# A change to a kernel

A Trainium2 kernel in raw Bass. Each change is traced through the code before it is run; then its result is given, and at the end why.

## The inputs

From the reference program:

~~~python
D_MODEL = 2048
BATCH = 1
SEQ = 256
DEPTH = 2
CHUNK = 64
N_MIXERS = 2
N_ATTN_LAYERS = (DEPTH + 1) // 2
N_SGU_LAYERS = DEPTH // 2
HEAD_DIM = 64
N_HEADS = D_MODEL // HEAD_DIM
N_KV_HEADS = 4
GROUP = N_HEADS // N_KV_HEADS
Q_WIDTH = N_HEADS * HEAD_DIM
KV_WIDTH = N_KV_HEADS * HEAD_DIM
QKV_WIDTH = Q_WIDTH + 2 * KV_WIDTH
WINDOW = 128
WINDOW_CHUNKS = WINDOW // CHUNK
BAND = WINDOW_CHUNKS * CHUNK
ROT_DIM = HEAD_DIM // 4
ROPE_THETA = 500000.0
NEG_INF = -1e30
SGU_BLOCK = 128
SGU_WIDTH = D_MODEL
SGU_GROUPS = 8
SGU_GROUP_DIM = SGU_WIDTH // SGU_GROUPS
D_FF = 4 * D_MODEL
NORM_EPS = 1e-6
POS_OFFSET_MAX = 65536
kernel_name = "hybrid_swa_sink_gmlp_trunk"
_drawn_inputs = setup_inputs
def setup_inputs(seed: int = 0) -> dict:
    key = jax.random.key(seed)
    ks = jax.random.split(key, 16)
    f32 = jnp.float32
    x = jax.random.normal(ks[0], (BATCH, SEQ, D_MODEL), f32)
    offsets = jax.random.randint(ks[1], (BATCH, 1), 0, POS_OFFSET_MAX, dtype=jnp.int32)
    positions = offsets + jnp.arange(SEQ, dtype=jnp.int32)[None, :]
    norm_gains = 1.0 + 0.05 * jax.random.normal(ks[2], (DEPTH, 4, D_MODEL), f32)
    attn_w_qkv = jax.random.normal(ks[3], (N_ATTN_LAYERS, D_MODEL, QKV_WIDTH), f32) * D_MODEL ** -0.5
    attn_w_o = jax.random.normal(ks[4], (N_ATTN_LAYERS, Q_WIDTH, D_MODEL), f32) * Q_WIDTH ** -0.5
    attn_sinks = jax.random.normal(ks[5], (N_ATTN_LAYERS, N_HEADS), f32)
    sgu_w_in = jax.random.normal(ks[6], (N_SGU_LAYERS, D_MODEL, 2 * SGU_WIDTH), f32) * D_MODEL ** -0.5
    sgu_ln_g = 1.0 + 0.05 * jax.random.normal(ks[7], (N_SGU_LAYERS, SGU_WIDTH), f32)
    sgu_ln_b = 0.02 * jax.random.normal(ks[8], (N_SGU_LAYERS, SGU_WIDTH), f32)
    sgu_w_s = jax.random.normal(ks[9], (N_SGU_LAYERS, SGU_GROUPS, SGU_BLOCK, SGU_BLOCK), f32) * SGU_BLOCK ** -0.5
    sgu_b_s = 0.1 * jax.random.normal(ks[10], (N_SGU_LAYERS, SGU_GROUPS, SGU_BLOCK), f32)
    sgu_w_out = jax.random.normal(ks[11], (N_SGU_LAYERS, SGU_WIDTH, D_MODEL), f32) * SGU_WIDTH ** -0.5
    mlp_w_up = jax.random.normal(ks[12], (DEPTH, D_MODEL, D_FF), f32) * D_MODEL ** -0.5
    mlp_w_down = jax.random.normal(ks[13], (DEPTH, D_FF, D_MODEL), f32) * D_FF ** -0.5
    return {"x": x, "positions": positions, "norm_gains": norm_gains,
            "attn_w_qkv": attn_w_qkv, "attn_w_o": attn_w_o, "attn_sinks": attn_sinks,
            "sgu_w_in": sgu_w_in, "sgu_ln_g": sgu_ln_g, "sgu_ln_b": sgu_ln_b,
            "sgu_w_s": sgu_w_s, "sgu_b_s": sgu_b_s, "sgu_w_out": sgu_w_out,
            "mlp_w_up": mlp_w_up, "mlp_w_down": mlp_w_down}
def setup_inputs(seed=0):
    import zlib
    import numpy as np
    out = dict(_drawn_inputs(seed))
    spreads = {}
    factors = {'attn_sinks': 6.809, 'sgu_ln_b': 5.769}
    for name, (base, spread) in spreads.items():
        noise = np.random.default_rng([zlib.crc32(name.encode()), seed]).standard_normal(out[name].shape)
        drawn = base * np.exp(spread * noise) if base else spread * noise
        out[name] = __import__('jax').numpy.asarray(drawn.astype(out[name].dtype))
    for name, factor in factors.items():
        out[name] = (out[name] * factor).astype(out[name].dtype)
    return out
~~~

## The kernel

This version passes the check below. Parts that the changes do not touch are left out, as marked.

~~~python
import math
from contextlib import ExitStack, contextmanager
import numpy as np
import concourse.bass as bass
from concourse import mybir
F32 = mybir.dt.float32
F32R = mybir.dt.float32r
I32 = mybir.dt.int32
ALU = mybir.AluOpType
ACT = mybir.ActivationFunctionType
AX_X = mybir.AxisListType.X
P = 128
SEQ = 256
TOK = SEQ // P
D = 2048
KB = D // P
COL = 512
NB = D // COL
SLAB_KB = 2
SLAB = SLAB_KB * COL
RAW_SLOTS = 4
SLOTS = 8
LEAD = 3
PAIRS = KB // SLAB_KB // 2
# ... lines 25 to 29 left out
ROT = HD // 4
HALF = ROT // 2
THETA = 500000.0
SG = 8
SGD = D // SG
EPS = 1e-6
SCALE = 1.0 / math.sqrt(HD)
# ... lines 37 to 42 stand in the diff
B_V = B_MLP0 + 2 * NB * QUARTERS
B_U, B_OUT = B_V + NB, B_V + 2 * NB
B_MLP1 = B_V + 3 * NB
BLOCKS = B_MLP1 + 2 * NB * QUARTERS
T_MLP0 = UNITS
T_V = T_MLP0
T_U = T_V + UNITS
# ... lines 50 to 52 left out
PI_2 = float(np.float32(math.floor((TWO_PI - PI_1) * 2.0 ** 19) / 2.0 ** 19))
PI_3 = float(np.float32(TWO_PI - PI_1 - PI_2))
ROUNDER = 1.5 * 2.0 ** 23
PI_MAX = float(np.nextafter(np.float32(math.pi), np.float32(0)))
class Chain:
    def __init__(self, eng, sem):
        self.eng, self.sem, self.n = eng, sem, 0
    def link(self, ins):
        self.n = self.n + 1
        ins.then_inc(self.sem, 1)
        self.eng.wait_ge(self.sem, self.n)
    @contextmanager
    def loop(self, start, end, links):
        before = self.n
        with self.eng.Fori(start, end) as i:
# ... lines 68 to 74 stand in the diff
        def sb(name, shape, dt=F32):
            return ctx.enter_context(nc.sbuf_tensor(name, shape, dt))
        def bank(name):
            return ctx.enter_context(nc.psum_tensor(name, [P, COL], F32))
        def sem(name):
            return ctx.enter_context(nc.semaphore(name))
        h = sb("h", [P, TOK, D])
        y = sb("y", [P, TOK, D])
        a_hi = sb("a_hi", [P, KB, SEQ], F32R)
        a_lo = sb("a_lo", [P, KB, SEQ], F32R)
        b_hi = sb("b_hi", [P, KB, SEQ], F32R)
        b_lo = sb("b_lo", [P, KB, SEQ], F32R)
        w_raw = sb("w_raw", [P, RAW_SLOTS, SLAB])
        w_hi = sb("w_hi", [P, SLOTS, SLAB], F32R)
        w_lo = sb("w_lo", [P, SLOTS, SLAB], F32R)
        gain = sb("gain", [P, D])
# ... lines 91 to 97 stand in the diff
        pre_ssq = sb("pre_ssq", [P, 2, TOK])
        sum_sq = sb("sum_sq", [P, TOK])
        mean_sq = sb("mean_sq", [P, TOK])
        root = sb("root", [P, TOK])
        r_in = sb("r_in", [P, TOK])
        r_out = sb("r_out", [P, TOK])
        pos_i = sb("pos_i", [P, TOK], I32)
# ... lines 105 to 115 left out
        sink_arg = sb("sink_arg", [P, 2, PAIRED])
        sink_exp = sb("sink_exp", [P, 2, PAIRED])
        p_sum = sb("p_sum", [P, 2, PAIRED])
        den = sb("den", [P, 2, PAIRED])
        r_den = sb("r_den", [P, 2, PAIRED])
        stats = sb("stats", [P, TOK, NB, 6])
# ... lines 122 to 127 stand in the diff
        k_cur = yf[:, 3072:3072 + SEQ]
        probs = [buf[:, 0:1024].rearrange("p (b n) -> p b n", b=2) for buf in (work, gain)]
        pT = [buf.rearrange("p (b n) -> p b n", b=2) for buf in (yf[:, 0:1024], work[:, 1024:2048])]
        v_band = work[:, 2048:2816].rearrange("p (v n) -> p v n", v=3)
        v_cur = work[:, 2816:3008].rearrange("p (v n) -> p v n", v=3)
        s_first = y[:, :, 0:COL]
        sT = work[:, 0:4 * SEQ].rearrange("p (k n) -> p k n", k=4)
        lnb = work[:, 0:D]
        wsT = work[:, D:D + SG * P].rearrange("p (g n) -> p g n", g=SG)
        acc = [bank("acc0"), bank("acc1")]
        tb = [bank("t0"), bank("t1")]
        scores = ctx.enter_context(nc.psum_tensor("scores", [P, 2, COL], F32))
        sc = [scores[:, 0, :], scores[:, 1, :]]
        ob = [bank("o0"), bank("o1")]
        sums_of = [acc, sc]
# ... lines 143 to 150 stand in the diff
        part_lo = sem("part_lo")
        pos_landed = sem("pos_landed")
        sinks_landed = sem("sinks_landed")
        ws_landed = sem("ws_landed")
        bs_landed = sem("bs_landed")
        row_landed = [sem(f"row_landed{i}") for i in range(6)]
        slab_landed = [sem(f"slab_landed{i}") for i in range(RAW_SLOTS)]
# ... lines 158 to 160 left out
        hi_made = sem("hi_made")
        lo_made = sem("lo_made")
        slab_used = sem("slab_used")
# ... lines 164 to 210 left out
        def product_done(eng, blk, t):
            if t == 0:
                eng.wait_ge(half_done, blk + 1)
            else:
                eng.wait_ge(slab_used, (blk + 1) * (2 * PAIRS))
# ... lines 216 to 220 left out
            return up_index(0, QUARTERS, j)
        def keys(c):
            return (CHUNK, 0) if c == 0 else (2 * CHUNK, (c - 1) * CHUNK)
        def slab_ahead(blk, i):
            i = i + 2 * LEAD
            return (blk, i) if i < 2 * PAIRS else (blk + 1, i - 2 * PAIRS)
# ... lines 227 to 234 stand in the diff
                sp.dma_start(h[:, t, f], x[0].rearrange("(t p) n -> p t n", p=P)[:, t, f]).then_inc(h_landed[n], 16)
            def load_block(blk, w, col, kb0=0, slabs=range(2 * PAIRS)):
                rows = w.rearrange("(k p) n -> p k n", p=P)
                for i in slabs:
                    at_least(sp, lo_made, blk * (2 * PAIRS) + (i + 1 - RAW_SLOTS))
                    src = rows[:, bass.ds(kb0 + i * SLAB_KB, SLAB_KB), bass.ds(col, COL)]
                    sp.dma_start(w_raw[:, i % RAW_SLOTS, :].rearrange("p (k n) -> p k n", k=SLAB_KB), src
                                 ).then_inc(slab_landed[i % RAW_SLOTS], 16)
            def load_mlp(base, layer):
                for q0, q1 in ((0, 1), (1, QUARTERS)):
                    with sp.Fori(q0, q1) as q:
                        with sp.Fori(0, NB) as j:
# ... lines 247 to 266 stand in the diff
                load_block(j + B_WO, w_o[0], j * COL)
            load_mlp(B_MLP0, 0)
            with sp.Fori(0, NB) as j:
                load_block(j + B_V, w_in[0], j * COL + D)
            with sp.Fori(0, NB) as j:
                load_block(j + B_U, w_in[0], j * COL)
            with sp.Fori(0, NB) as j:
                load_block(j + B_OUT, w_out[0], j * COL)
            load_mlp(B_MLP1, 1)
            for n in range(UNITS):
                t, c = n // NB, n % NB
                f = slice(c * COL, (c + 1) * COL)
                sp.wait_ge(out_ready, n + 1)
                sp.dma_start(out[0, t * P:(t + 1) * P, f], h[:, t, f]).then_inc(out_stored, 16)
            sp.wait_ge(out_stored, 16 * UNITS)
        @block.gpsimd
        def _(pool):
# ... lines 284 to 287 left out
            for i in range(HALF):
                f = float(np.float32(THETA) ** np.float32(-2.0 * i / ROT))
# ... lines 290 to 293 left out
            load_row(0, gain[:, :], gains[0, 1])
            pool.dma_start(bs_cols[:, :], b_s_cols).then_inc(bs_landed, 16)
            pool.wait_ge(y_scaled, 2 * NB)
            load_row(1, gain[:, :], gains[0, 3])
            nc.gpsimd.memset(wsT[CHUNK:P, :, 0:CHUNK], 0.0).then_inc(ws_masked, 1)
            pool.dma_start(wsT[0:CHUNK, :, :], w_s_turned[0:CHUNK]).then_inc(ws_landed, 16)
            pool.dma_start(wsT[CHUNK:P, :, CHUNK:P], w_s_turned[CHUNK:P, :, CHUNK:P]).then_inc(ws_landed, 16)
            pool.wait_ge(b_ready, up_index(0, QUARTERS, 0))
            load_row(3, lnb, ln_b[0])
# ... lines 303 to 305 left out
            load_row(2, gain[:, :], ln_g[0])
            pool.wait_ge(normed, 2 * NB)
            load_row(4, gain[:, :], gains[1, 1])
            pool.wait_ge(y_scaled, 6 * NB)
            load_row(5, gain[:, :], gains[1, 3])
        @block.tensor
        def _(pe):
            def multiply_slab(blk, act_hi, act_lo, i, t, bank=acc, back=2, parts=range(SLAB_KB)):
                if i == 0 and not (isinstance(blk, int) and blk <= B_Q):
                    pe.wait_ge(acc_free, blk * 2 + (t + 1 - 2 * back))
                if t == 0 and parts[-1] == SLAB_KB - 1:
                    pe.wait_ge(lo_made, blk * (2 * PAIRS) + (i + 1))
                for k in parts:
                    kb = i * SLAB_KB + k
                    tok = slice(t * P, (t + 1) * P)
                    col = slice(k * COL, (k + 1) * COL)
                    w1, w2 = w_hi[:, i % SLOTS, col], w_lo[:, i % SLOTS, col]
                    nc.tensor.matmul(bank[t][:, :], lhsT=act_hi[:, kb, tok], rhs=w1, start=(kb == 0), stop=False)
                    nc.tensor.matmul(bank[t][:, :], lhsT=act_hi[:, kb, tok], rhs=w2, start=False, stop=False)
                    last = nc.tensor.matmul(bank[t][:, :], lhsT=act_lo[:, kb, tok], rhs=w1,
                                            start=False, stop=(kb == KB - 1))
                if t == 1:
                    last.then_inc(slab_used, 1)
                elif i == 2 * PAIRS - 1:
                    last.then_inc(half_done, 1)
            def multiply(blk, x_hi, x_lo, pair, t, between=None, j=0, back=2):
                multiply_slab(blk, x_hi, x_lo, 2 * pair, t, sums_of[j % 2], back)
                if between:
                    between()
                multiply_slab(blk, x_hi, x_lo, 2 * pair + 1, t, sums_of[j % 2], back)
# ... lines 336 to 343 left out
            def last_block(blk, use0=None):
# ... lines 345 to 347 left out
                for t in range(TOK):
                    for i in range(4, 8):
                        if t == 1 and i == 7 and use0 is not None:
                            transpose_unit(0, use0)
                        multiply_slab(blk, b_hi, b_lo, i, t, sums_of[(NB - 1) % 2])
                if use0 is not None:
                    transpose_unit(1, use0)
            def idle_products(count):
                zeros = b_hi[:, 0:2, :].rearrange("p k n -> p (k n)")
# ... lines 357 to 378 stand in the diff
                for step, (t, i) in enumerate(order):
                    pe.wait_ge(t_lo, (use0 + UNIT.index((i // 2, t))) * 4 + (i % 2 + 1) * SLAB_KB)
                    multiply_slab(blk, a_hi, a_lo, i, t)
                    if step in units:
                        transpose_unit(units[step], use0)
                h_base[0] += UNITS
            h_base = [0]
            def plain_block(blk, x_hi, x_lo, hooks=None, between=None, j=0, back=2):
                for pair in range(PAIRS):
                    for half in range(TOK):
                        multiply(blk, x_hi, x_lo, pair, half, (between or {}).get((pair, half)), j, back)
                        for step in (hooks or {}).get((pair, half), ()):
                            step()
            def first_down(blk, index):
                for pair in range(PAIRS):
# ... lines 394 to 402 left out
            def score(g, half):
# ... lines 404 to 409 left out
                for i in range(2):
                    c = 2 * half + i
                    nk, k0 = keys(c)
                    for a in range(2):
                        for e in range(2):
                            row = slice(e * HD, (e + 1) * HD)
# ... lines 416 to 446 left out
            def attend(blk, g, x_hi, x_lo, in_o=False):
# ... lines 448 to 461 left out
                plain_block(blk, x_hi, x_lo, steps, between, back=1)
            def mlp(base, layer, use0, then):
                def quarter(q, blk, first, then=None, last=False):
                    if isinstance(q, int):
                        if first:
                            first_block(blk, use0)
                        else:
                            plain_block(blk, a_hi, a_lo)
                        for j in range(1, NB):
                            plain_block(blk + j, a_hi, a_lo, j=j)
                    else:
                        with pe.Fori(0, NB // 2) as j:
                            for odd in range(2):
                                plain_block(j * 2 + (blk + odd), a_hi, a_lo, j=odd)
                    first_down(blk + NB, lambda j: b_index(layer, q, j))
                    for j in range(1, NB - 1 if last else NB):
                        plain_block(blk + (NB + j), b_hi, b_lo, j=j)
                    if last:
                        last_block(blk + 2 * NB - 1, then)
                quarter(0, base, True)
                with pe.Fori(1, QUARTERS - 1) as q:
# ... lines 483 to 489 stand in the diff
                pe.wait_ge(rotated, 1)
                for g in range(KVH):
                    last = nc.tensor.transpose(tb[t][:, g * P:(g + 1) * P], k_sb[:, t, g * P:(g + 1) * P],
                                               ident[:, :])
                last.then_inc(kt_filled, 1)
            plain_block(B_Q, a_hi, a_lo, {(1, 1): [lambda: transpose_k(0)], (2, 0): [lambda: transpose_k(1)]})
            pe.wait_ge(kt_copied, 2)
            with pe.Fori(0, KVH - 1) as g:
                attend(g + (B_Q + 1), g, a_hi, a_lo)
# ... lines 499 to 505 left out
            for j in range(1, NB):
                plain_block(j + B_V, a_hi, a_lo, j=j)
# ... lines 508 to 520 left out
            plain_block(B_U, a_hi, a_lo, {
                (1, 0): [first_gates], (2, 0): [lambda: gate(1)],
                (3, 0): [lambda: gate(2)], (3, 1): [lambda: gate(3)]})
            for j in range(1, NB):
                plain_block(j + B_U, a_hi, a_lo, j=j)
# ... lines 526 to 531 left out
        def _(act):
            def split_slab(blk, i):
                act.wait_ge(slab_landed[i % RAW_SLOTS],
                            blk * (32 * PAIRS // RAW_SLOTS) + 16 * (i // RAW_SLOTS + 1))
                at_least(act, slab_used, blk * (2 * PAIRS) + (i + 1 - SLOTS))
                nc.scalar.activation(w_hi[:, i % SLOTS, :], w_raw[:, i % RAW_SLOTS, :], ACT.Copy).then_inc(hi_made, 1)
            def split_slabs(blk, pair):
                for i in (2 * pair, 2 * pair + 1):
                    split_slab(blk, i)
            def split_next(blk, *slabs):
                for i in slabs:
                    if not (isinstance(blk, int) and blk == BLOCKS - 1 and i + 2 * LEAD >= 2 * PAIRS):
                        split_slab(*slab_ahead(blk, i))
            def split_ahead(blk, pair):
                split_next(blk, 2 * pair, 2 * pair + 1)
            def split_unit(n, use0, norm):
                pair, t = UNIT[n]
                act.wait_ge(t_filled, use0 + n + 1)
                for k in range(4):
                    kb = 4 * pair + k
                    last = nc.scalar.activation(a_hi[:, kb, t * P:(t + 1) * P], tb[n % 2][:, k * P:(k + 1) * P],
                                                ACT.Copy, scale=gain_cols[:, norm * KB + kb:norm * KB + kb + 1])
                last.then_inc(t_hi, 1)
            def turned_to_b(n, j):
                act.wait_ge(s_turned, n + 1)
                nc.scalar.activation(b_hi[:, bass.ds(j * 4, 4), :], sT, ACT.Copy).then_inc(b_hi_made, 1)
            def take_root(tok=slice(0, TOK)):
                norms[0] += 1
                act.wait_ge(norm_mean, norms[0])
                nc.scalar.activation(root[:, tok], mean_sq[:, tok], ACT.Sqrt).then_inc(norm_root, 1)
            def last_root(t, n):
                norms[0] += 1
                act.wait_ge(norm_mean, norms[0])
                act.wait_ge(y_squared, n + 2 * (NB - 1) + t + 1)
                nc.scalar.activation(root[:, t:t + 1], ssq[:, t, NB - 1:NB], ACT.Sqrt, scale=1.0 / D,
                                     bias=mean_sq[:, t:t + 1]).then_inc(norm_root, 1)
            norms = [0]
            def square_h(t, part):
                f = slice(part * D // 2, (part + 1) * D // 2)
# ... lines 571 to 610 stand in the diff
                def square(t, part):
                    act.wait_ge(h_ready, h0 + UNIT.index((2 * part + 1, t)) + 1)
                    square_h(t, part)
                split_unit(2, use0, norm)
                split_ahead(blk - 1, 3)
                split_unit(3, use0, norm)
# ... lines 617 to 627 left out
                take_root()
# ... lines 629 to 635 left out
            def read_out(blk, t, dst, func, j=0):
                product_done(act, blk, t)
                act.wait_ge(acc_free, blk * 2 + t)
                return nc.scalar.activation(dst, sums_of[j % 2][t][:, :], func, scale=r_in[:, t:t + 1])
            def square_y(blk, j, t, n):
                act.wait_ge(acc_free, blk * 2 + (t + 1))
                at_least(act, y_squared, j * TOK + (n + t))
                nc.scalar.activation(junk[:, :], y[:, t, bass.ds(j * COL, COL)], ACT.Square,
                                     accum_out=ssq[:, t, bass.ds(j, 1)]).then_inc(y_squared, 1)
            def product_to_y(base, j, n=None):
                for pair in range(PAIRS):
# ... lines 647 to 650 left out
            def last_block(blk, n, then=None):
                for pair in range(PAIRS - 1):
# ... lines 653 to 660 left out
            def mlp(base, layer, use0, n, then):
# ... lines 662 to 670 left out
                def quarter(q, blk, first, last):
                    if first:
                        first_block(blk, use0, 4 * layer + 2, lambda t: up_tile(blk, t, 0, s_first))
                        for pair in range(PAIRS):
# ... lines 675 to 677 left out
                    else:
                        for pair in range(PAIRS):
# ... lines 680 to 698 left out
                            product_to_y(blk + NB, j, n)
                        last_block(blk + 2 * NB - 1, n, then)
                    else:
                        with act.Fori(1, NB) as j:
                            product_to_y(blk + NB, j)
                quarter(0, base, True, False)
# ... lines 705 to 712 stand in the diff
                product_done(act, B_KV, t)
                once = sc[t][:, 0:256].rearrange("p (g d) -> p g d", g=KVH)
                nc.scalar.activation(k_sb[:, t, :].rearrange("p (g e d) -> p g e d", g=KVH, e=2),
                                     once.unsqueeze(2).to_broadcast([P, KVH, 2, HD]), ACT.Copy,
                                     scale=r_in[:, t:t + 1]).then_inc(qkv_evac, 1)
                nc.scalar.activation(v_band[:, 2 * t, :], sc[t][:, 256:512], ACT.Copy, scale=r_in[:, t:t + 1]
# ... lines 719 to 722 left out
            split_next(B_KV, 7)
            def q_evac(blk, t):
                read_out(blk, t, s[:, t, :], ACT.Copy).then_inc(acc_free, 1)
            split_ahead(B_Q, 0)
            split_ahead(B_Q, 1)
            for t in range(TOK):
                act.wait_ge(kt_filled, t + 1)
                nc.scalar.activation(kT[:, :, t * P:(t + 1) * P],
                                     tb[t][:, :].rearrange("p (g n) -> p g n", g=KVH), ACT.Copy
                                     ).then_inc(kt_copied, 1)
                split_next(B_Q, 4 + t)
            split_next(B_Q, 6)
            q_evac(B_Q, 0)
            q_evac(B_Q, 1)
            split_next(B_Q, 7)
            def copy_qT(g):
                act.wait_ge(qt_filled, g * 2 + 1)
                nc.scalar.activation(qT[:, 0:2, :, :].rearrange("p c h n -> p h c n"),
                                     tb[0][:, :].rearrange("p (h c n) -> p h c n", h=PAIRED, c=2), ACT.Copy
                                     ).then_inc(qt_copied_act, 1)
            def exponentials(g, half):
                act.wait_ge(max_made, g * 2 + (half + 1))
                for i in range(2):
                    nk, _ = keys(2 * half + i)
                    for m in range(PAIRED):
                        e, a = m // 2, m % 2
                        nc.scalar.activation(probs[half][:, i, m * P:m * P + nk],
                                             scores[:, e, (2 * i + a) * P:(2 * i + a) * P + nk], ACT.Exp,
                                             bias=neg_max[:, i, m:m + 1], scale=SCALE,
                                             accum_out=p_sum[:, i, m:m + 1])
                nc.scalar.activation(sink_exp[:, :, :], sink_arg[:, :, :], ACT.Exp).then_inc(exp_made, 1)
            def copy_pT(g, half):
# ... lines 755 to 758 left out
                for i in range(2):
                    nk, _ = keys(2 * half + i)
                    last = nc.scalar.activation(pT[half][0:nk, i, :], tb[i][0:nk, :], ACT.Copy)
                last.then_inc(pt_copied, 1)
            def split_o(g, half):
                act.wait_ge(o_filled, g * 2 + (half + 1))
                for i in range(2):
                    c = 2 * half + i
                    last = nc.scalar.activation(b_hi[:, bass.ds(g * PAIRED, PAIRED), c * CHUNK:(c + 1) * CHUNK],
                                                ob[half][:, i * 256:i * 256 + 256].rearrange(
                                                    "p (h n) -> p h n", h=PAIRED), ACT.Copy)
# ... lines 770 to 792 left out
            with act.Fori(0, KVH - 1) as g:
                attend(g + (B_Q + 1), g, True)
# ... lines 795 to 802 left out
            def v_tile(j, t):
                read_out(j + B_V, t, y[:, t, j * COL:(j + 1) * COL], ACT.Gelu_apprx_tanh, j).then_inc(acc_free, 1)
# ... lines 805 to 808 left out
            for j in range(1, NB):
                for pair in range(PAIRS):
# ... lines 811 to 816 left out
            take_root()
            for pair in range(1, PAIRS):
# ... lines 819 to 840 left out
        def _(dve):
# ... lines 842 to 844 left out
            def split_slab(blk, i):
                dve.wait_ge(hi_made, blk * (2 * PAIRS) + (i + 1))
                nc.vector.tensor_tensor(w_lo[:, i % SLOTS, :], w_raw[:, i % RAW_SLOTS, :],
                                        w_hi[:, i % SLOTS, :].bitcast(F32), ALU.subtract).then_inc(lo_made, 1)
            def split_slabs(blk, pair):
                for i in (2 * pair, 2 * pair + 1):
                    split_slab(blk, i)
            def split_next(blk, *slabs):
                for i in slabs:
                    if not (isinstance(blk, int) and blk == BLOCKS - 1 and i + 2 * LEAD >= 2 * PAIRS):
                        split_slab(*slab_ahead(blk, i))
            def split_ahead(blk, pair):
                split_next(blk, 2 * pair, 2 * pair + 1)
            def split_unit(n, use0, norm):
                pair, t = UNIT[n]
                dve.wait_ge(t_hi, use0 + n + 1)
                for k in range(4):
                    kb = 4 * pair + k
                    tok = slice(t * P, (t + 1) * P)
                    nc.vector.scalar_tensor_tensor(
                        out=a_lo[:, kb, tok], in0=tb[n % 2][:, k * P:(k + 1) * P],
                        scalar=gain_cols[:, norm * KB + kb:norm * KB + kb + 1],
                        in1=a_hi[:, kb, tok].bitcast(F32), op0=ALU.mult, op1=ALU.subtract).then_inc(t_lo, 1)
# ... lines 868 to 874 left out
            def turn(blk, values=s):
                dve.wait_ge(lo_made, blk * (2 * PAIRS) + 4)
# ... lines 877 to 881 left out
            def low_of_b(n, j):
                dve.wait_ge(b_hi_made, n + 1)
                at = (slice(None), bass.ds(j * 4, 4))
                nc.vector.tensor_tensor(b_lo[at], sT, b_hi[at].bitcast(F32), ALU.subtract).then_inc(b_ready, 1)
# ... lines 886 to 888 left out
            def update_h(n, done=h_ready):
                pair, t = UNIT[n]
                f = slice(pair * COL, (pair + 1) * COL)
# ... lines 892 to 895 left out
            def mean(tok=slice(0, TOK)):
                norms[0] += 1
                nc.vector.tensor_scalar(mean_sq[:, tok], sum_sq[:, tok], 1.0 / D, EPS, ALU.mult, ALU.add
                                        ).then_inc(norm_mean, 1)
            def inverse(dst, tok=slice(0, TOK)):
                dve.wait_ge(norm_root, norms[0])
                nc.vector.reciprocal(dst[:, tok], root[:, tok]).then_inc(norm_done, 1)
            def kv_block():
# ... lines 904 to 923 stand in the diff
                sums[0] += 2 * TOK
                dve.wait_ge(norm_sum, sums[0])
                link(nc.vector.tensor_tensor(sum_sq[:, :], pre_ssq[:, 0, :], pre_ssq[:, 1, :], ALU.add))
                mean()
                inverse(r_in)
                split_next(B_KV, 6)
            def first_block(blk, use0, norm):
                split_unit(2, use0, norm)
                split_ahead(blk - 1, 3)
                update_h(4)
                split_unit(3, use0, norm)
                update_h(5)
                split_unit(4, use0, norm)
                update_h(6)
                split_next(blk, 0)
# ... lines 939 to 952 left out
            def tile_to_y(blk, j, add, t):
                dst = y[:, t, bass.ds(j * COL, COL)]
# ... lines 955 to 963 left out
            def scale_y(j, t, n):
                dst = y[:, t, bass.ds(j * COL, COL)]
                dve.wait_ge(y_squared, j * TOK + (n + t + 1))
                nc.vector.tensor_tensor(dst, dst, gain[:, bass.ds(j * COL, COL)], ALU.mult).then_inc(y_scaled, 1)
            def scale_to_s(blk, t):
                dve.wait_ge(acc_free, 2 * blk + t + 1)
                nc.vector.tensor_tensor(s[:, t, :], y[:, t, D - COL:D], gain[:, D - COL:D], ALU.mult
                                        ).then_inc(y_scaled, 1)
            def product_to_y(blk0, j, add, n=None):
                for pair in range(PAIRS):
# ... lines 974 to 978 left out
            def finish_y(blk0, add, n, then=None):
# ... lines 980 to 982 left out
                for pair in range(PAIRS - 1):
# ... lines 984 to 986 left out
                nc.vector.tensor_scalar(mean_sq[:, :], sum_sq[:, :], 1.0 / D, EPS, ALU.mult, ALU.add
                                        ).then_inc(norm_mean, 2)
                for t in range(TOK):
                    tok = slice(t, t + 1)
# ... lines 991 to 1000 left out
                    inverse(r_out, tok)
# ... lines 1002 to 1007 left out
            def mlp(base, layer, use0, n, then):
# ... lines 1009 to 1011 left out
                def quarter(q, blk, first, last):
# ... lines 1013 to 1020 left out
                    else:
                        for pair in range(PAIRS):
# ... lines 1023 to 1043 left out
            def rotary_angles():
                dve.wait_ge(pos_landed, 16)
                link(nc.vector.tensor_copy(pos_f[:, :], pos_i[:, :]))
# ... lines 1047 to 1054 left out
                link(nc.vector.tensor_scalar(turns[:, :, :, :], turns[:, :, :, :], ROUNDER, None, ALU.subtract))
                for n, part in enumerate((PI_1, PI_2, PI_3)):
# ... lines 1057 to 1066 left out
            def rotate(x, tiles, heads):
# ... lines 1068 to 1075 left out
                nc.vector.tensor_tensor(t1, part[0], part[1], ALU.subtract)
# ... lines 1077 to 1079 left out
            rotate(k_sb.rearrange("p t (h d) -> p t h d", h=GROUP), slice(0, TOK), GROUP)
            split_next(B_KV, 7)
            split_ahead(B_Q, 0)
            dve.wait_ge(acc_free, 2 * B_KV + 2)
            nc.vector.tensor_copy(v_band[0:CHUNK, 1, :], v_band[CHUNK:P, 0, :])
            link(nc.vector.tensor_copy(v_band[CHUNK:P, 1, :], v_band[0:CHUNK, 2, :]))
            split_ahead(B_Q, 1)
            split_ahead(B_Q, 2)
            split_next(B_Q, 6)
            def rotate_q(blk, t):
                dve.wait_ge(acc_free, blk * 2 + (t + 1))
                rotate(s[:, t:t + 1, :].rearrange("p t (h d) -> p t h d", h=GROUP), slice(t, t + 1), GROUP)
            rotate_q(B_Q, 0)
            rotate_q(B_Q, 1)
            split_next(B_Q, 7)
            dve.wait_ge(sinks_landed, 16)
            for i in range(2):
                half = slice(i * CHUNK, (i + 1) * CHUNK)
# ... lines 1098 to 1114 left out
            def row_max(g, half):
# ... lines 1116 to 1124 left out
                nc.vector.tensor_tensor(sink_arg[:, :, :], neg_max[:, :, :], sink, ALU.subtract
# ... lines 1126 to 1136 left out
            def turn_p(g, dsts):
                dve.wait_ge(probs_made, g * 2 + 1)
                for dst in dsts:
                    for src in range(4):
                        heads = probs[0][src * 32:src * 32 + 32].rearrange("p b (m n) -> p b m n", n=P)
                        turned = pT[0][dst * 32:dst * 32 + 32].rearrange("p b (m n) -> p b m n", n=P)
                        i = slice(0, 2) if dst < 2 else slice(1, 2)
# ... lines 1144 to 1147 left out
            def split_o(g, half):
                dve.wait_ge(o_hi, g * 2 + (half + 1))
                for i in range(2):
                    c = 2 * half + i
                    at = (slice(None), bass.ds(g * PAIRED, PAIRED), slice(c * CHUNK, (c + 1) * CHUNK))
                    o = ob[half][:, i * 256:i * 256 + 256].rearrange("p (h n) -> p h n", h=PAIRED)
                    last = nc.vector.tensor_tensor(b_lo[at], o, b_hi[at].bitcast(F32), ALU.subtract)
# ... lines 1155 to 1184 left out
            with chain.loop(0, KVH - 1, LINKS) as g:
                attend(g + (B_Q + 1), g, True)
# ... lines 1187 to 1194 left out
            def v_stats(j):
                for t in range(TOK):
                    dve.wait_ge(acc_free, j * 2 + (2 * B_V + t + 1))
                    nc.vector.bn_stats(stats[:, t, bass.ds(j, 1), :].rearrange("p a n -> p (a n)"),
                                       y[:, t, bass.ds(j * COL, COL)]).then_inc(dve_chain, 1)
                    chain.n = chain.n + 1
            v_stats(0)
            with chain.loop(1, NB - 1, TOK) as j:
                for pair in range(PAIRS):
                    split_ahead(j + B_V, pair)
                v_stats(j)
            for pair in range(PAIRS):
# ... lines 1207 to 1220 left out
            def layer_norm(c):
                f = slice(c * COL, (c + 1) * COL)
                for t in range(TOK):
                    last = nc.vector.scalar_tensor_tensor(out=y[:, t, f], in0=y[:, t, f], scalar=moments[:, t, 0:1],
                                                          in1=gain[:, f], op0=ALU.subtract, op1=ALU.mult)
# ... lines 1226 to 1237 left out
            def apply_gates(j):
                for t in range(TOK):
                    dve.wait_ge(acc_free, j * 2 + (2 * B_U + t + 1))
                    nc.vector.tensor_tensor(s[:, t, :], s[:, t, :], y[:, t, bass.ds(j * COL, COL)], ALU.mult
                                            ).then_inc(gated, 1)
            layer_norm(0)
            for pair in range(1, PAIRS):
# ... lines 1245 to 1263 left out
                scale_y(0, t, 4 * NB)
            finish_y(B_OUT, False, 4 * NB, (T_MLP1 - UNITS, 6))
            mlp(B_MLP1, 1, T_MLP1 - UNITS, 6 * NB, None)
def kernel(**inputs):
    import concourse.bacc as bacc
    from concourse.bass_utils import run_bass_kernel_spmd
# ... lines 1270 to 1279 stand in the diff
        "sgu_w_in": inputs["sgu_w_in"],
        "sgu_ln_g": inputs["sgu_ln_g"],
        "sgu_ln_b": inputs["sgu_ln_b"],
        "sgu_w_s_turned": inputs["sgu_w_s"][0].transpose(2, 0, 1),
        "sgu_b_s_cols": inputs["sgu_b_s"][0].T,
        "sgu_w_out": inputs["sgu_w_out"],
# ... lines 1286 to 1290 left out
    for name, value in sent.items():
        a = np.ascontiguousarray(value)
# ... lines 1293 to 1295 left out
    trunk(nc, *args, out)
    r = run_bass_kernel_spmd(nc, [arrays], core_ids=[0])
    return r.results[0]["out_0"]
~~~

## The check

Each version is built for the chip and then run in the instruction-level simulator with its race detector on. The run must end, and the outputs must be finite and agree with the reference within bounds. A version can fail by a data race, a semaphore race, a deadlock, NaN or inf, wrong values, a read of memory that it has not written, or a refusal by the build. The simulator fills memory that was never written with NaN and refuses most reads of bytes that still belong to an earlier tile.

## Change 1, to the kernel above

~~~diff
--- before.py
+++ after.py
@@ -37,6 +37,7 @@
 UNIT = [(0, 0), (1, 0), (2, 0), (0, 1), (1, 1), (2, 1), (3, 0), (3, 1)]
 UNITS = len(UNIT)
 X_PARTS = [(0,), (1,)] + [(2 * i, 2 * i + 1) for i in range(1, KB // SLAB_KB)]
+HALVED = 4
 H_PARTS = [(t, part) for part in range(2) for t in range(TOK)]
 B_KV, B_Q, B_WO = 0, 1, 5
 B_MLP0 = B_WO + NB
@@ -68,7 +69,7 @@
             self.n = (i - start) * links + before
             yield i
         self.n = before + (end - start) * links
-def trunk(nc, x, x_cols, pos_cols, gains, gain_cols_in, w_qkv, w_o, sinks, w_in, ln_g, ln_b, w_s_turned, b_s_cols, w_out,
+def trunk(nc, x, x_first_in, x_cols, pos_cols, gains, w_qkv, w_o, sinks, w_in, ln_g, ln_b, w_s_turned, b_s_cols, w_out,
           w_up, w_down, out):
     ctx = ExitStack()
     with ctx:
@@ -91,7 +92,7 @@
         s = sb("s", [P, TOK, COL])
         work = sb("work", [P, 3072])
         ident = sb("ident", [P, P])
-        gain_cols = sb("gain_cols", [P, 8 * KB])
+        x_first = sb("x_first", [P, SEQ + 8 * KB])
         warm = sb("warm", [P, 1])
         bs_cols = sb("bs_cols", [P, SG])
         ssq = sb("ssq", [P, TOK, NB])
@@ -122,6 +123,7 @@
         moments = sb("moments", [P, TOK, 2])
         yf = y[:, :, :].rearrange("p t n -> p (t n)")
         xT = yf[:, :].rearrange("p (k n) -> p k n", k=KB)
+        gain_cols = x_first[:, SEQ:SEQ + 8 * KB]
         k_sb = yf[:, 0:1024].rearrange("p (t n) -> p t n", t=TOK)
         kT = yf[:, 1024:2048].rearrange("p (g n) -> p g n", g=KVH)
         qT = yf[:, 2048:3072].rearrange("p (c h n) -> p c h n", c=4, h=PAIRED)
@@ -143,8 +145,7 @@
         junk = ob[1]
         x_landed = [sem(f"x_landed{i}") for i in range(len(X_PARTS))]
         h_landed = [sem(f"h_landed{i}") for i in range(len(H_PARTS))]
-        gains_landed = sem("gains_landed")
-        part_landed = sem("part_landed")
+        part_landed = [sem(f"part_landed{i}") for i in range(HALVED)]
         x_hi = sem("x_hi")
         x_lo = sem("x_lo")
         part_hi = sem("part_hi")
@@ -227,8 +228,15 @@
         @block.sync
         def _(sp):
             def load_x(n):
-                kb = slice(X_PARTS[n][0], X_PARTS[n][-1] + 1)
-                sp.dma_start(xT[:, kb, :], x_cols[:, kb, :]).then_inc(x_landed[n], 16)
+                if n == 0:
+                    sp.dma_start(x_first[:, :], x_first_in).then_inc(x_landed[n], 16)
+                else:
+                    kb = slice(X_PARTS[n][0], X_PARTS[n][-1] + 1)
+                    sp.dma_start(xT[:, kb, :], x_cols[:, kb, :]).then_inc(x_landed[n], 16)
+            def load_half(kb):
+                i, k = kb // SLAB_KB, kb % SLAB_KB
+                sp.dma_start(w_raw[:, i, k * COL:(k + 1) * COL], w_qkv[0][kb * P:(kb + 1) * P, D:D + COL]
+                             ).then_inc(slab_landed[i] if k else part_landed[i], 16)
             def load_h(n):
                 t, part = H_PARTS[n]
                 f = slice(part * D // 2, (part + 1) * D // 2)
@@ -247,20 +255,21 @@
                             load_block(q * (2 * NB) + j + base, w_up[layer], q * D + j * COL)
                         with sp.Fori(0, NB) as j:
                             load_block(q * (2 * NB) + j + (base + NB), w_down[layer], j * COL, q * KB)
-            for k in range(SLAB_KB):
-                load_x(k)
-                sp.dma_start(w_raw[:, 0, k * COL:(k + 1) * COL], w_qkv[0][k * P:(k + 1) * P, D:D + COL]
-                             ).then_inc(slab_landed[0] if k else part_landed, 16)
+            load_x(0)
+            load_x(1)
             for i in range(1, 2 * PAIRS):
                 load_x(i + 1)
-                load_block(B_KV, w_qkv[0], D, slabs=[i])
+                if i < HALVED:
+                    load_half(2 * i)
+                    load_half(2 * i + 1)
+                else:
+                    load_block(B_KV, w_qkv[0], D, slabs=[i])
+            load_block(B_Q, w_qkv[0], 0, slabs=[0])
             load_h(0)
-            load_h(1)
-            load_block(B_Q, w_qkv[0], 0, slabs=[0, 1])
-            load_h(2)
-            load_block(B_Q, w_qkv[0], 0, slabs=[2])
-            load_h(3)
-            load_block(B_Q, w_qkv[0], 0, slabs=range(3, 2 * PAIRS))
+            load_block(B_Q, w_qkv[0], 0, slabs=[1])
+            for n in range(1, len(H_PARTS)):
+                load_h(n)
+            load_block(B_Q, w_qkv[0], 0, slabs=range(2, 2 * PAIRS))
             with sp.Fori(1, NB) as j:
                 load_block(j + B_Q, w_qkv[0], j * COL)
             with sp.Fori(0, NB) as j:
@@ -357,22 +366,26 @@
                 for _ in range(count):
                     nc.tensor.matmul(ob[1][:, :], lhsT=zeros[:, 0:P], rhs=zeros, start=True, stop=True)
             def kv_block():
-                w1, w2 = w_hi[:, 0, 0:COL], w_lo[:, 0, 0:COL]
                 tok = [slice(t * P, (t + 1) * P) for t in range(TOK)]
-                pe.wait_ge(x_hi, 1)
-                pe.wait_ge(part_hi, 1)
+                for kb in range(KB - SLAB_KB):
+                    i, k = kb // SLAB_KB, kb % SLAB_KB
+                    halved = i < HALVED and k == 0
+                    w1, w2 = (w[:, i, k * COL:(k + 1) * COL] for w in (w_hi, w_lo))
+                    pe.wait_ge(x_hi, kb + 1)
+                    pe.wait_ge(part_hi if halved else hi_made, i + 1)
+                    for t in range(TOK):
+                        nc.tensor.matmul(sc[t], lhsT=a_hi[:, kb, tok[t]], rhs=w1, start=(kb == 0), stop=False)
+                    pe.wait_ge(x_lo, kb + 1)
+                    for t in range(TOK):
+                        nc.tensor.matmul(sc[t], lhsT=a_lo[:, kb, tok[t]], rhs=w1, start=False, stop=False)
+                    pe.wait_ge(part_lo if halved else lo_made, i + 1)
+                    for t in range(TOK):
+                        last = nc.tensor.matmul(sc[t], lhsT=a_hi[:, kb, tok[t]], rhs=w2, start=False, stop=False)
+                    if k == 1:
+                        last.then_inc(slab_used, 1)
+                pe.wait_ge(x_lo, KB)
                 for t in range(TOK):
-                    nc.tensor.matmul(sc[t], lhsT=a_hi[:, 0, tok[t]], rhs=w1, start=True, stop=False)
-                pe.wait_ge(x_lo, 1)
-                for t in range(TOK):
-                    nc.tensor.matmul(sc[t], lhsT=a_lo[:, 0, tok[t]], rhs=w1, start=False, stop=False)
-                pe.wait_ge(part_lo, 1)
-                for t in range(TOK):
-                    nc.tensor.matmul(sc[t], lhsT=a_hi[:, 0, tok[t]], rhs=w2, start=False, stop=False)
-                for i in range(2 * PAIRS):
-                    pe.wait_ge(x_lo, (i + 1) * SLAB_KB)
-                    for t in range(TOK):
-                        multiply_slab(B_KV, a_hi, a_lo, i, t, sc, parts=range(0 if i else 1, SLAB_KB))
+                    multiply_slab(B_KV, a_hi, a_lo, 2 * PAIRS - 1, t, sc)
             def first_block(blk, use0):
                 order = [(t, i) for t in range(TOK) for i in range(6)] + [(t, i) for t in range(TOK) for i in (6, 7)]
                 units = {0: 2, 2: 3, 4: 4, 6: 5, 8: 6, 10: 7}
@@ -483,7 +496,7 @@
                     quarter(q, q * (2 * NB) + base, False)
                 quarter(QUARTERS - 1, base + (QUARTERS - 1) * 2 * NB, False, then, True)
             pe.wait_ge(zeros_made, 1)
-            idle_products(10)
+            idle_products(8)
             kv_block()
             def transpose_k(t):
                 pe.wait_ge(consts_made, 2)
@@ -571,40 +584,41 @@
                 nc.scalar.activation(b_hi[:, 8 * part + 4 * t:8 * part + 4 * t + 4, :].rearrange("p k n -> p (k n)"),
                                      h[:, t, f], ACT.Square, accum_out=pre_ssq[:, part, t:t + 1]).then_inc(norm_sum, 1)
             def kv_block(evac):
+                def raw_x(kb):
+                    return x_first[:, 0:SEQ] if kb == 0 else xT[:, kb, :]
                 def gained(kb):
-                    nc.scalar.activation(a_hi[:, kb, :], xT[:, kb, :], ACT.Copy, scale=gain_cols[:, kb:kb + 1]
+                    nc.scalar.activation(a_hi[:, kb, :], raw_x(kb), ACT.Copy, scale=gain_cols[:, kb:kb + 1]
                                          ).then_inc(x_hi, 1)
+                def split_half(kb):
+                    i, k = kb // SLAB_KB, kb % SLAB_KB
+                    col = slice(k * COL, (k + 1) * COL)
+                    act.wait_ge(slab_landed[i] if k else part_landed[i], 16)
+                    nc.scalar.activation(w_hi[:, i, col], w_raw[:, i, col], ACT.Copy
+                                         ).then_inc(hi_made if k else part_hi, 1)
                 def square_x(n):
                     act.wait_ge(h_landed[n], 16)
                     square_h(*H_PARTS[n])
-                act.wait_ge(gains_landed, 16)
-                act.wait_ge(x_landed[0], 16)
-                gained(0)
-                act.wait_ge(part_landed, 16)
-                nc.scalar.activation(w_hi[:, 0, 0:COL], w_raw[:, 0, 0:COL], ACT.Copy).then_inc(part_hi, 1)
-                act.wait_ge(x_landed[1], 16)
-                gained(1)
-                act.wait_ge(slab_landed[0], 16)
-                nc.scalar.activation(w_hi[:, 0, COL:SLAB], w_raw[:, 0, COL:SLAB], ACT.Copy).then_inc(hi_made, 1)
-                for i in range(1, 2 * PAIRS):
-                    act.wait_ge(x_landed[i + 1], 16)
-                    for kb in X_PARTS[i + 1]:
+                for n, kbs in enumerate(X_PARTS):
+                    act.wait_ge(x_landed[n], 16)
+                    for kb in kbs:
                         gained(kb)
-                    split_slab(B_KV, i)
+                        if kb // SLAB_KB < HALVED:
+                            split_half(kb)
+                    if kbs[0] // SLAB_KB >= HALVED:
+                        split_slab(B_KV, kbs[0] // SLAB_KB)
+                act.dma_start(pos_i[:, :], pos_cols).then_inc(pos_landed, 16)
                 act.dma_start(sink_rows[:, :], sinks[0].partition_broadcast(P)).then_inc(sinks_landed, 16)
                 split_next(B_KV, 2)
                 square_x(0)
                 split_next(B_KV, 3)
-                square_x(1)
+                for n in range(1, len(H_PARTS)):
+                    square_x(n)
+                take_root()
                 split_next(B_KV, 4)
-                square_x(2)
-                split_next(B_KV, 5)
-                square_x(3)
-                take_root()
-                split_next(B_KV, 6)
                 act.wait_ge(norm_done, norms[0])
                 evac(0)
                 evac(1)
+                split_next(B_KV, 5, 6)
             def first_block(blk, use0, norm, evac):
                 h0 = h_seen[0]
                 h_seen[0] += UNITS
@@ -705,8 +719,9 @@
                 with act.Fori(1, QUARTERS - 1) as q:
                     quarter(q, q * (2 * NB) + base, False, False)
                 quarter(QUARTERS - 1, base + (QUARTERS - 1) * 2 * NB, False, True)
-            act.dma_start(gain_cols[:, :], gain_cols_in).then_inc(gains_landed, 16)
-            act.dma_start(pos_i[:, :], pos_cols).then_inc(pos_landed, 16)
+            for k in range(SLAB_KB):
+                act.dma_start(w_raw[:, 0, k * COL:(k + 1) * COL], w_qkv[0][k * P:(k + 1) * P, D:D + COL]
+                              ).then_inc(slab_landed[0] if k else part_landed[0], 16)
             act.wait_ge(consts_made, 2)
             nc.scalar.activation(warm[:, :], ident[:, 0:1], ACT.Sqrt)
             def kv_evac(t):
@@ -904,20 +919,22 @@
                 def low_of_x(kb):
                     dve.wait_ge(x_hi, kb + 1)
                     nc.vector.scalar_tensor_tensor(
-                        out=a_lo[:, kb, :], in0=xT[:, kb, :], scalar=gain_cols[:, kb:kb + 1],
+                        out=a_lo[:, kb, :], in0=x_first[:, 0:SEQ] if kb == 0 else xT[:, kb, :],
+                        scalar=gain_cols[:, kb:kb + 1],
                         in1=a_hi[:, kb, :].bitcast(F32), op0=ALU.mult, op1=ALU.subtract).then_inc(x_lo, 1)
-                low_of_x(0)
-                dve.wait_ge(part_hi, 1)
-                nc.vector.tensor_tensor(w_lo[:, 0, 0:COL], w_raw[:, 0, 0:COL], w_hi[:, 0, 0:COL].bitcast(F32),
-                                        ALU.subtract).then_inc(part_lo, 1)
-                low_of_x(1)
-                dve.wait_ge(hi_made, 1)
-                nc.vector.tensor_tensor(w_lo[:, 0, COL:SLAB], w_raw[:, 0, COL:SLAB], w_hi[:, 0, COL:SLAB].bitcast(F32),
-                                        ALU.subtract).then_inc(lo_made, 1)
-                for i in range(1, 2 * PAIRS):
-                    for kb in X_PARTS[i + 1]:
+                def split_half(kb):
+                    i, k = kb // SLAB_KB, kb % SLAB_KB
+                    col = slice(k * COL, (k + 1) * COL)
+                    dve.wait_ge(hi_made if k else part_hi, i + 1)
+                    nc.vector.tensor_tensor(w_lo[:, i, col], w_raw[:, i, col], w_hi[:, i, col].bitcast(F32),
+                                            ALU.subtract).then_inc(lo_made if k else part_lo, 1)
+                for kbs in X_PARTS:
+                    for kb in kbs:
                         low_of_x(kb)
-                    split_slab(B_KV, i)
+                        if kb // SLAB_KB < HALVED:
+                            split_half(kb)
+                    if kbs[0] // SLAB_KB >= HALVED:
+                        split_slab(B_KV, kbs[0] // SLAB_KB)
                 split_next(B_KV, 2, 3)
                 rotary_angles()
                 split_next(B_KV, 4, 5)
@@ -1270,10 +1287,10 @@
     x, gains = inputs["x"], inputs["norm_gains"]
     sent = {
         "x": x,
+        "x_first": np.concatenate([x[0].T[0:P], gains.reshape(8 * KB, P).T], axis=1),
         "x_cols": x[0].T.reshape(KB, P, SEQ).transpose(1, 0, 2),
         "pos_cols": inputs["positions"][0].reshape(TOK, P).T,
         "norm_gains": gains,
-        "gain_cols": gains.reshape(8 * KB, P).T,
         "attn_w_qkv": inputs["attn_w_qkv"],
         "attn_w_o": inputs["attn_w_o"],
         "attn_sinks": inputs["attn_sinks"],
~~~

### Trace

1. The hunks, in order.
- Constants: adds `HALVED = 4`.
- Signature: adds `x_first_in`, drops `gain_cols_in`.
- SBUF: `gain_cols` [P,128] becomes `x_first` [P,384], with `gain_cols` a view of its columns 256 to 383.
- Semaphores: `gains_landed` goes, `part_landed` becomes four.
- sync: `load_x(0)` fills `x_first`; slabs 1 to 3 load as halves; the `load_h` and B_Q loads are reordered.
- tensor: `kv_block` loops over `kb`, waiting on `x_hi`, `x_lo`, `part_*`, `hi_made`, `lo_made`; `idle_products` goes from 10 to 8.
- scalar: `kv_block` uses halves; the `split_next`, `square_x` and `take_root` order changes; the queue now issues slab 0's two DMAs and a later `pos_i` DMA.
- vector: halves in `kv_block`, kb 0 read from `x_first`.
- Host: `x_first` added, `gain_cols` removed.

2. Host and signature. The dict order is x, x_first, x_cols, pos_cols, norm_gains, attn_w_qkv; the signature is x, x_first_in, x_cols, pos_cols, gains, w_qkv. They match. `x[0].T[0:P]` is [128,256] and `gains.reshape(128,128).T` is [128,128], giving [128,384], the shape of `x_first`. `x_cols[:, 0, :]` is `x[0].T[0:128]`, the same data.

3. Space. Is the 1024-byte growth per partition a risk? The large printed buffers are h and y 32768, the four a/b buffers 65536, w_raw 16384, w_hi and w_lo 65536, gain 8192, s 4096, work 12288, ident 512 and x_first 1536: 206848 bytes. The usable figure in the Trainium skill (SBUF) is about 208 KiB, 212992 bytes. That leaves about 6,000 for the small buffers, and lines 105 to 115 are left out, so the exact total cannot be formed. The printed small ones are tens to hundreds of bytes each, so nothing printed shows an overflow.

4. First loads. `x_landed[0]` reaches 16 when `x_first` has landed whole, gains included, so `gained(0)` after `act.wait_ge(x_landed[n], 16)` has both operands. Column kb 0 of `xT` is no longer written; is it still read? `raw_x(0)` and the vector side's `x_first[:, 0:SEQ] if kb == 0` both avoid it. Closed. Vector waits `x_hi >= 1` before it, so the landing is ordered for it through scalar.

5. Slab semaphores. Slab 0: scalar's DMAs raise `part_landed[0]` to 16 and `slab_landed[0]` to 16. Slab 4 on sync also raises `slab_landed[0]`. Can the two mix? Sync waits `lo_made >= 0 + 4 + 1 - 4 = 1`; `lo_made` 1 follows `hi_made` 1, which follows scalar's wait on `slab_landed[0] >= 16`. They are ordered. Slabs 1 to 3: kb 2, 4, 6 raise `part_landed[1..3]`; kb 3, 5, 7 raise `slab_landed[1..3]`. Slab 4 then takes `slab_landed[0]` to 32, and `split_slab(0, 4)` waits 16*(4//4+1) = 32. Counts agree. B_Q slab 0 takes it to 48, and its wait is 32 + 16 = 48.

6. Does reuse of slot 0 cover the first half too? The `part_lo` subtraction is issued on vector before the `lo_made` one, and the Trainium skill (PSUM) calls the VectorE queue strict FIFO; sync's wait is on the later one. The scalar read of that half precedes `part_hi` 1, for which vector waits. Closed for slabs 0 to 3.

7. Scalar and vector loops. `X_PARTS` has 9 entries. n=0: `gained(0)`, `split_half(0)`, `part_hi` 1. n=1: `gained(1)`, `split_half(1)`, `hi_made` 1. n=4: kb 6 and 7, `part_hi` 4, `hi_made` 4. n=5: kb 8 and 9, then `split_slab(0, 4)`, `hi_made` 5. n=8: slab 7, `hi_made` 8. Vector mirrors this order: `part_lo` 4, `lo_made` 8, `x_lo` 16. No cycle here.

8. Tensor. kb=0 waits `x_hi` 1, `part_hi` 1, `x_lo` 1, `part_lo` 1. kb=1 waits `hi_made` 1 and `lo_made` 1. kb=8 (i=4, k=0) is not halved and waits `hi_made` 5 and `lo_made` 5. kb=13 increments `slab_used` to 7. Then `multiply_slab(B_KV, ..., 7, t, sc)` waits `lo_made` 8, raises `half_done` to 1 at t=0 and `slab_used` to 8 at t=1, with `stop` at kb 15. `start` occurs at kb=0 only, and `sc[0]` and `sc[1]` are separate 2 KiB banks, so neither clear touches the other group. Sound.

9. Scalar's tail after the loop. `slab_ahead(0, i)` gives (1, i-2) for i of 2 or more. The new order is: `split_next(B_KV, 2)` → (1,0), `hi_made` 9; `square_x(0)`; `split_next(B_KV, 3)` → (1,1), `hi_made` 10; `square_x(1..3)`; `take_root()`; `split_next(B_KV, 4)` → (1,2), `hi_made` 11; wait `norm_done`; `evac(0)`, `evac(1)`; then (1,3) and (1,4). `take_root` sets `norms[0]` to 1 and runs `act.wait_ge(norm_mean, norms[0])`, so scalar stops until `norm_mean >= 1`.

10. Who raises `norm_mean`? Vector's `mean()` in its own `kv_block`. Is it reached by then? That code reads `split_next(B_KV, 2, 3)`, `rotary_angles()`, `split_next(B_KV, 4, 5)`, and only then `dve.wait_ge(norm_sum, sums[0])`, the sum, `mean()`, `inverse(r_in)`. The hunk ends on `split_next(B_KV, 4, 5)` (old line 923) and the next printed line is `sums[0] += 2 * TOK`, so nothing lies between.

11. Vector's `split_next(B_KV, 4, 5)` calls `split_slab(1, 2)`, which waits `hi_made >= 1*8 + 2 + 1 = 11`. From step 9 `hi_made` stands at 10 when scalar enters `take_root`; the eleventh increment is the (1,2) split that scalar issues after it. So vector waits for `hi_made` 11 ahead of `mean()`, and scalar waits for `norm_mean` 1 ahead of that split. Can another increment break it? `hi_made` is raised only by scalar's splits, and `norm_mean` otherwise only in later norms and `finish_y`, behind this point in vector's queue. In the old order scalar split (1,2) and (1,3) before `take_root`, so the vector order worked; the diff moved one side only. The cycle holds on every schedule.

12. Remaining places. Sync waits at most `lo_made` 12 for B_Q slab 7; with `lo_made` stuck at 10 it blocks at slab 6 (needs 8 + 7 - 4 = 11), after all `load_h`, so the squares do complete. `pos_i` lands for `rotary_angles` since scalar issues its DMA before `split_next(B_KV, 2)`. Tensor finishes `kv_block` and then lacks the evacuated keys. No earlier race or uninitialised read appears in the printed lines.

13. Weighing. Loads, halves, counts and matmul order all close. The scalar and vector queues wait on each other, `norm_mean` 1 against `hi_made` 11, regardless of timing. The forecast is a deadlock early in the run, just after the KV product.

Verdict before the run: it deadlocks (chance of passing: 3 in 100).

### Result

The version deadlocked.

~~~text
DeadlockException: Deadlock detected!
simulate(): machine quiescent with 47 timeline(s) still parked — deadlock:
  core 0 I-11778: parked on SemWait { wait: SyncWait { sync_type: semaphore, id: 138, ant_name: Some("hi_made"), wait_mode: sem_ge_imm, wait_value: Some(11), wait_reg: None }, receive_overhead_ns: 7 }
  core 0 I-1221: parked on SemWait { wait: SyncWait { sync_type: semaphore, id: 171, ant_name: Some("pt_filled"), wait_mode: sem_ge_imm, wait_value: Some(5), wait_reg: None }, receive_overhead_ns: 8 }
  core 0 I-1430: parked on SemWait { wait: SyncWait { sync_type: semaphore, id: 139, ant_name: Some("lo_made"), wait_mode: sem_ge_imm, wait_value: Some(11), wait_reg: None }, receive_overhead_ns: 29 }
[cut]
~~~

## Trying a fix

Step 11 found this: the message's `hi_made` 11 is its vector wait, and `lo_made` 11 its step 12 consequence on sync; the message is cut before any `norm_mean` wait. Vector must reach `mean()` before splits 4 and 5, which keeps scalar's earlier root.

~~~diff
--- before.py
+++ after.py
@@ -938,5 +938,4 @@
                 split_next(B_KV, 2, 3)
                 rotary_angles()
-                split_next(B_KV, 4, 5)
                 sums[0] += 2 * TOK
                 dve.wait_ge(norm_sum, sums[0])
@@ -944,5 +943,5 @@
                 mean()
                 inverse(r_in)
-                split_next(B_KV, 6)
+                split_next(B_KV, 4, 5, 6)
             def first_block(blk, use0, norm):
                 split_unit(2, use0, norm)
~~~

Vector now needs only `hi_made` 10 before `mean()`, so `norm_mean`, `norm_root` and `norm_done` follow in turn. Splits 4, 5 and 6 keep their order and count. The last two now wait for scalar's evacuations, whose printed waits need only the KV product and `norm_done`. A left-out wait in `kv_evac` or a race that the deadlock hid is the remaining risk, and a small one. Chance of passing: 88 in 100.

The patched version passed the check.

The run confirms that the reorder cures the deadlock and that `kv_evac` holds no wait that blocks it; the patched version was not run on a chip. It gives up splits 4 and 5 ahead of vector's wait for `norm_sum`, and no part of the change. The try places `lo_made` 11 "on sync", but the tensor queue waits for 11 too, at slab 2 (8 + 2 + 1), and the message does not name the queue.

## Why change 1 failed

The deciding rule is in the code's own wait values: a queue runs in order, so two queues hang when each waits for an increment that the other issues behind its own wait. Before the change scalar ran `split_next(B_KV, 4)` and `split_next(B_KV, 5)` ahead of `take_root()`, which kept vector's line safe. A chip would hang too (not run): the Trainium skill (Debugging Trainium Hangs) lists an unsatisfiable set of semaphore waits among the causes.

The trace in hindsight. Step 12 is wrong on one point: it has the tensor queue stop for lack of the evacuated keys, but `plain_block(B_Q, ...)` reaches slab 2, where `multiply_slab` waits for `lo_made` 8 + 2 + 1 = 11, before its hook at (1, 1) calls `transpose_k(0)`, so it stops there; the verdict does not depend on this. Steps 9 to 11 decided it and hold. Step 12's value of 11 for sync at slab 6 recounts rightly.

Step 3 left the space total open because lines were left out; the run reached the simulator, so the build found room. Its “tens to hundreds of bytes each” is not exact: `warm` takes 4 bytes per partition and `sum_sq` 8, which does not change its conclusion. The patched version keeps the load, half-slab and tensor hunks untouched and passes, which settles the doubts closed in steps 4 to 8 for the simulator. The parked `pt_filled` wait was not traced; it is likely a later consequence.

To carry over. When a change moves a wait on one engine past work that another engine consumes, list both queues' order around that wait with the semaphore counts, and check that the waits form no cycle: one queue may wait for an increment that the other issues behind a wait, but not when that wait needs, directly or through further queues, an increment that the first issues only after its own.
